# A change to a kernel

A Trainium2 kernel in raw Bass for eight cores. Each change is traced through the code before it is run; then its result is given, and at the end why.

## The inputs

From the reference program:

~~~python
D_MODEL = 1024
BATCH = 8
SEQ = 2048
DEPTH = 2
DEC_BATCH = 128
DEC_SEQ = 8
PAST_LEN = 16384
PAGE_SIZE = 128
MIX = D_MODEL
W_A = MIX // 4
W_B = MIX // 4
W_C = MIX // 4
W_D = MIX - W_A - W_B - W_C
K_A = 3
H_B = 4
DV = W_B // H_B
DK = DV // 2
GATE_RANK = 16
GATE_TAU = 16.0
GLA_CHUNK = 16
K_C = 31
H_D = 4
D_CHUNK = 128
D_FF = 4 * D_MODEL
ALPHA = (2 * DEPTH) ** 0.25
BETA = (8 * DEPTH) ** -0.25
LN_EPS = 1e-5
SEG = (3 * W_A, H_B * DK, H_B * DK, W_B, W_B, GATE_RANK, 2 * W_C, 2 * W_D)
IN_COLS = int(sum(SEG))
SPLIT_AT = tuple(int(s) for s in np.cumsum(SEG)[:-1])
kernel_name = 'hymba_style_conv_gla_conformer_gmlp_step'
def setup_inputs(seed: int = 0) -> dict:
    key = jax.random.key(seed)
    ks = jax.random.split(key, 32)
    def nrm(k, shape, s):
        return jax.random.normal(k, shape, jnp.float32) * s
    return {
        'x_prompt': nrm(ks[0], (BATCH, SEQ, D_MODEL), 1.0),
        'x_sample': nrm(ks[1], (DEC_BATCH, DEC_SEQ, D_MODEL), 1.0),
        'state_conv_a': nrm(ks[2], (DEPTH, DEC_BATCH, K_A - 1, W_A), 1.0),
        'state_gla': nrm(ks[3], (DEPTH, DEC_BATCH, H_B, DK, DV), 0.5),
        'state_conv_c': nrm(ks[4], (DEPTH, DEC_BATCH, K_C - 1, W_C), 0.5),
        'w_in': nrm(ks[5], (DEPTH, D_MODEL, IN_COLS), D_MODEL ** -0.5),
        'a_conv_w': nrm(ks[6], (DEPTH, K_A, W_A), K_A ** -0.5),
        'b_gate_w2': nrm(ks[7], (DEPTH, GATE_RANK, H_B * DK), GATE_RANK ** -0.5),
        'b_gate_b': nrm(ks[8], (DEPTH, H_B * DK), 0.01),
        'b_norm_g': 1.0 + nrm(ks[9], (DEPTH, W_B), 0.01),
        'c_conv_w': nrm(ks[10], (DEPTH, K_C, W_C), K_C ** -0.5),
        'c_conv_b': nrm(ks[11], (DEPTH, W_C), 0.01),
        'c_ln_g': 1.0 + nrm(ks[12], (DEPTH, W_C), 0.01),
        'c_ln_b': nrm(ks[13], (DEPTH, W_C), 0.01),
        'd_ln_g': 1.0 + nrm(ks[14], (DEPTH, W_D), 0.01),
        'd_ln_b': nrm(ks[15], (DEPTH, W_D), 0.01),
        'd_ws': nrm(ks[16], (DEPTH, H_D, D_CHUNK, D_CHUNK), D_CHUNK ** -0.5),
        'd_bs': 1.0 + nrm(ks[17], (DEPTH, H_D, D_CHUNK), 0.01),
        'w_out': nrm(ks[18], (DEPTH, MIX, D_MODEL), BETA * MIX ** -0.5),
        'ln1_g': 1.0 + nrm(ks[19], (DEPTH, D_MODEL), 0.01),
        'ln1_b': nrm(ks[20], (DEPTH, D_MODEL), 0.01),
        'w_ff1': nrm(ks[21], (DEPTH, D_MODEL, D_FF), D_MODEL ** -0.5),
        'w_ff2': nrm(ks[22], (DEPTH, D_FF, D_MODEL), BETA * D_FF ** -0.5),
        'ln2_g': 1.0 + nrm(ks[23], (DEPTH, D_MODEL), 0.01),
        'ln2_b': nrm(ks[24], (DEPTH, D_MODEL), 0.01),
    }
~~~

## The kernel

This version passes the check below. Parts that the changes do not touch are left out, as marked.

~~~python
import numpy as np
import ml_dtypes
from contextlib import ExitStack
import concourse.bass as bass
import concourse.mybir as mybir
from concourse.bass_utils import run_bass_kernel_spmd
F32 = mybir.dt.float32
BF16 = mybir.dt.bfloat16
ALU = mybir.AluOpType
AF = mybir.ActivationFunctionType
AX = mybir.AxisListType
DEPTH = 2
ALPHA = float((2 * DEPTH) ** 0.25)
EPS = 1e-5
NCV = 77
NSB = 4
SMP = 2
NBLK = NSB * DEPTH
NACC = 9
WCOLS = 4224
ON_DVE = (1, 3, 5)
MT = [(1024, 1552), (512, 1024), (0, 512), (1552, 2064), (2064, 2576)]
def layer(k):
    return k // NSB
def has_sample(k):
    return k % NSB == SMP
def is_last(k):
    return k % NSB == NSB - 1
def nchunks(k):
    return 5 if has_sample(k) else 4
def toks(k):
    return [(0, 512, "p")] + ([(512, 128, "s")] if has_sample(k) else [])
def pairs(k):
    return [(0, 2), (2, 2)] + ([(4, 1)] if has_sample(k) else [])
def gid(k, c):
    return 16 if c == 4 else (k % NSB) * 4 + c
def acc_seq(k, c):
    return 4 * k + sum(1 for q in range(k) if has_sample(q)) + c
MORDER = [0, 1, 2, 4, 3]
PLAIN = list(range(2, 18))
AHEAD = [2, 3, 6, 4, 5, 7, 10, 8, 9, 11, 14, 12, 13, 15, 16, 17]
def ff_tiles(k):
    return PLAIN if has_sample(k) else AHEAD
FRING = [("m", 0, ti) for ti in MORDER[2:]] + [("f", k, j) for k in range(NBLK) for j in ff_tiles(k)]
MRING = [("m", 0, 0), ("m", 0, 1), ("f", 0, 0), ("f", 0, 1)]
for _k in range(1, NBLK):
    MRING += [("m", _k, ti) for ti in MORDER] + [("f", _k, 0), ("f", _k, 1)]
PLACE = {t: ("fr", i) for i, t in enumerate(FRING)}
PLACE.update({t: ("mr", i) for i, t in enumerate(MRING)})
DEPTH_OF = {"fr": 3, "mr": 2}
def tile_before(tile):
    ring, i = PLACE[tile]
    j = i - DEPTH_OF[ring]
    return None if j < 0 else (FRING if ring == "fr" else MRING)[j]
def tile_after(tile):
    ring, i = PLACE[tile]
    lst = FRING if ring == "fr" else MRING
    j = i + DEPTH_OF[ring]
    return lst[j] if j < len(lst) else None
def image_of(tile):
    kind, k, j = tile
    return layer(k) * 23 + (j if kind == "m" else 5 + j)
def last_use(tile):
    kind, k, j = tile
    if kind == "m":
        t = len(toks(k)) - 1
        return {0: ("g", k, 1, t), 1: ("k", k, t), 2: ("ab", k, 1, t), 3: ("ca", k, 1, t), 4: ("du", k, 1, t)}[j]
    if j < 2:
        return ("op", k, nchunks(k) - 1, j)
    q, r = divmod(j - 2, 4)
    if r < 2:
        return ("up", k, q, r * 4 + 3, len(toks(k)) - 1)
    return ("dn", k, q, r - 2, nchunks(k) - 1)
def first_stage(tile):
    kind, k, j = tile
    if kind == "m":
        return {0: ("lr", k), 1: ("ah", k, 0), 2: ("ac", k, 0), 3: ("cg", k, 0), 4: ("dv", k, 0)}[j]
    if j < 2:
        return ("op", k, 0, j)
    q, r = divmod(j - 2, 4)
    return ("up", k, q, r * 4) if r < 2 else ("dn", k, q, r - 2, 0)
def last_stage(tile):
    kind, k, j = tile
    if kind == "m":
        return {0: ("g", k, 1), 1: ("k", k), 2: ("ab", k, 1), 3: ("ca", k, 1), 4: ("du", k, 1)}[j]
    if j < 2:
        return ("op", k, nchunks(k) - 1, j)
    q, r = divmod(j - 2, 4)
    return ("up", k, q, r * 4 + 3) if r < 2 else ("dn", k, q, r - 2, nchunks(k) - 1)
PE_US = {"turn": 0.45, "lr": 1.73, "v": 1.75, "gate": 0.87, "g": 1.73, "ah": 1.73, "q": 1.73, "k": 1.73, "ktr": 0.25,
         "ac": 1.73, "ab": 1.73, "aconv": 0.65, "sc": 0.25, "ds": 0.11, "go": 0.25, "gt": 0.25, "cg": 1.73, "ca": 1.73,
         "cconv": 6.7, "csum": 0.87, "dv": 1.75, "du": 1.73, "sp": 0.45, "op": 1.73, "tr": 0.45, "up": 1.73, "dn": 1.73,
         "sg": 0.5, "sd": 0.25, "si": 0.15}
def us_of(stage):
    t = PE_US.get(stage[0], 0.0)
    if has_sample(stage[1]) and stage[0] in ("lr", "g", "ah", "q", "k", "ac", "ab", "cg", "ca", "du", "up"):
        t *= 1.25
    if stage[0] == "cconv" and stage[2] == 1:
        t = 1.8
    return t
def room_of(stage):
    if stage[0] in ("pause", "cpad"):
        return 4.0 if stage[0] == "pause" else 3.0
    if stage[0] in ("sd", "sg"):
        return 2.0
    if stage[0] == "turn":
        return 3.5
    return max(us_of(stage), 0.7) if us_of(stage) else 0.0
def mixer_stages(k):
    s = has_sample(k)
    out = []
    if s:
        out += [("aload", k)]
    n = nchunks(k)
    if k < 2:
        out += [("pause", k), ("x0", k, 0)]
        for c in range(n):
            out += ([("x0", k, c + 1)] if c + 1 < n else []) + [("turn", k, c)]
    else:
        for c in range(n):
            out += ([("pause", k)] if c == 0 else []) + [("turn", k, c)] + ([("xr", k, c + 2)] if c + 2 < n else [])
    if k % NSB == 0:
        out += [("mcon", k), ("dw", k)]
    out += [("lr", k), ("v", k, 0), ("gate", k), ("v", k, 1)]
    if s:
        out += [("v", k, 2)]
    out += [("g", k, 0), ("scan", k), ("g", k, 1), ("ah", k, 0), ("ah", k, 1), ("q", k), ("k", k)] + ([("ahist", k)] if s else [])
    out += [("ac", k, 0), ("kmask", k), ("ac", k, 1), ("ktr", k), ("ab", k, 0), ("ab", k, 1), ("sc", k, 0), ("ds", k, 0), ("aconv", k, 0), ("aconv", k, 1)]
    if s or is_last(k):
        out += [("aout", k)]
    out += [("sc", k, 1), ("ds", k, 1), ("dv", k, 0), ("go", k, 0)] + ([("dw2", k)] if k % NSB == 0 else [])
    out += [("sc", k, 2), ("ds", k, 2), ("dv", k, 1), ("go", k, 1), ("gn", k, 0), ("sc", k, 3), ("ds", k, 3)]
    if s:
        out += [("s0", k), ("dv", k, 2)]
    out += [("dn1", k), ("du", k, 0), ("du", k, 1), ("gnb", k, 0), ("go", k, 2), ("dn2", k), ("gt", k, 0), ("go", k, 3), ("gn", k, 1)]
    if is_last(k):
        out += [("gout", k)]
    if s:
        out += [("sp", k, 0), ("sp", k, 1), ("sp", k, 2), ("sc", k, 4), ("gnb", k, 1), ("gt", k, 1), ("sgm", k, 0), ("sgm", k, 1)]
        for r in range(4):
            out += [("sg", k, r)] + ([("sgm", k, r + 2)] if r < 2 else [])
        out += [("si", k), ("gn", k, 2), ("cpad", k), ("gnb", k, 2), ("gt", k, 2), ("sdm", k, 0), ("sdm", k, 1)]
        for r in range(4):
            out += [("sd", k, r)] + ([("sdm", k, r + 2)] if r < 2 else [])
        out += [("sout", k), ("cload", k), ("cg", k, 0), ("cg", k, 1), ("ca", k, 0), ("ca", k, 1), ("cst", k)]
    else:
        out += [("cg", k, 0), ("sp", k, 0), ("cg", k, 1), ("sp", k, 1), ("gnb", k, 1), ("ca", k, 0), ("gt", k, 1), ("ca", k, 1)]
    for t in range(len(toks(k))):
        out += [("cconv", k, t, 0), ("cconv", k, t, 1), ("csum", k, t), ("cn", k, t)]
    if s or is_last(k):
        out += [("cout", k)]
    return out
def op_stages(k):
    return [("op", k, c, ch) for c in range(nchunks(k)) for ch in range(2)]
def up_stages(k, q):
    return [("up", k, q, hc) for hc in range(8)]
def dn_stages(k, q):
    return [("dn", k, q, ch, c) for ch in range(2) for c in range(nchunks(k))]
def weave(fs, ms):
    total, mtotal = sum(us_of(x) for x in fs), sum(room_of(x) for x in ms)
    out, done, mdone, prev, j = [], 0.0, 0.0, 0.0, 0
    for x in fs:
        out.append(x)
        done += us_of(x)
        while j < len(ms):
            room = room_of(ms[j])
            if mdone - (0.0 if room else 0.7 * prev) > mtotal * min(1.0, 1.05 * done / total):
                break
            out.append(ms[j])
            mdone += room
            prev = room or prev
            j += 1
    return out + ms[j:]
def mix(xs, ys, first):
    out = xs[:first]
    rest = xs[first:]
    for i in range(max(len(rest), len(ys))):
        out += ys[i:i + 1] + rest[i:i + 1]
    return out
def spread(xs, ys, lead, step):
    out, j, at = [], 0, lead
    for i, x in enumerate(xs):
        out.append(x)
        while j < len(ys) and i + 1 >= at:
            out.append(ys[j])
            j += 1
            at += step
    return out + ys[j:]
def ff_parts(k):
    if has_sample(k):
        return [x for q in range(3) for x in up_stages(k, q) + dn_stages(k, q)], up_stages(k, 3), dn_stages(k, 3)
    u = [up_stages(k, q)[h:h + 4] for q in range(4) for h in (0, 4)]
    d = [dn_stages(k, q) for q in range(4)]
    return u[0] + u[1] + u[2] + d[0] + u[3] + u[4] + d[1] + u[5] + u[6] + d[2], u[7], d[3]
def tail_stages(k):
    _, ups, dn = ff_parts(k)
    if k + 1 == NBLK:
        return ups + dn
    n = nchunks(k + 1)
    return spread(ups, op_stages(k + 1), 1, 0.5) + spread(dn, [("tr", k + 1, c) for c in range(n)], len(dn) - n - 1, 1)
def all_stages():
    first = op_stages(0) + [("tr", 0, c) for c in range(nchunks(0))]
    turns = [x for x in mixer_stages(1) if x[0] in ("pause", "x0", "turn")]
    rest = [x for x in mixer_stages(1) if x not in turns]
    fs = ff_parts(0)[0]
    out = mixer_stages(0) + spread(first[:8], turns, 1, 0.4) + weave(first[8:] + fs[:20], rest) + fs[20:] + tail_stages(0)
    for k in range(1, NBLK):
        fs = ff_parts(k)[0]
        out += (weave(fs, mixer_stages(k + 1)) if k + 1 < NBLK else fs) + tail_stages(k)
    return out
def with_followers(stages):
    todo, out, now = [], [], 0.0
    def later(us, *stage):
        todo.append((now + us, len(out) + len(todo), stage))
    later(0.0, "ln", 0, 0)
    later(0.0, "ln", 0, 1)
    for c in range(min(NACC, len(CHUNKS))):
        later(0.0 if c < 4 else 20.0, "al", *CHUNKS[c])
    for i, j in enumerate([0, 1] + ff_tiles(0)):
        later(8.0 * i, "wy", 0, j)
    for s in stages:
        while todo and min(todo)[0] <= now:
            x = min(todo)
            todo.remove(x)
            out.append(x[2])
        due = []
        if s[0] == "tr":
            due = [("n0", s[1], 0, s[2]), ("n1", s[1], s[2]), ("n1b", s[1], s[2]), ("nc", s[1], s[2])]
        elif s[0] in ("x0", "op") and acc_seq(s[1], s[2]) >= NACC:
            k, c = CHUNKS[acc_seq(s[1], s[2]) - NACC]
            due = [("n0", k, 1, c), ("n2", k, c), ("n2b", k, c)]
        for x in sorted(todo):
            if x[2] in due:
                todo.remove(x)
                out.append(x[2])
        out.append(s)
        now += us_of(s)
        k = s[1]
        if s[0] == "op" and s[3]:
            later(0.9, "n0", k, 0, s[2])
            later(2.0, "n1", k, s[2])
            later(4.5, "n1b", k, s[2])
            if s[2] < 2:
                later(4.6, "nc", k, s[2])
        elif s[0] == "dn" and s[2] == 3 and s[3]:
            c = s[4]
            later(0.9, "n0", k, 1, c)
            later(2.0, "n2", k, c)
            later(4.5, "n2b", k, c)
            later(7.0, "st", k, c)
            a = acc_seq(k, c) + NACC
            if a < len(CHUNKS):
                later(11.0, "al", *CHUNKS[a])
            if c == nchunks(k) - 1 and k == NSB - 1:
                later(9.0, "ln", k + 1, 1)
        if s[0] == "tr" and s[2] + 2 < nchunks(k):
            later(0.0, "nc", k, s[2] + 2)
        if s[0] == "tr" and s[2] >= nchunks(k) - 2 and 1 <= k < NBLK - 1:
            later(0.0, "xr", k + 1, s[2] - nchunks(k) + 2)
        if s[0] == "tr" and s[2] == nchunks(k) - 1 and k == NSB - 1:
            later(1.0, "ln", k + 1, 0)
    while todo:
        x = min(todo)
        todo.remove(x)
        out.append(x[2])
    return out
def with_transfers(stages):
    first, last = {}, {}
    for t in PLACE:
        first.setdefault(first_stage(t), []).append(t)
        last.setdefault(last_stage(t), []).append(t)
    out = [("wl", t[1], t) for t in [("m", 0, 0), ("m", 0, 1)] + FRING[:3]]
    for s in stages:
        for t in first.get(s, ()):
            if t[0] == "m" and t[1] == 0:
                out.append(("ws", 0, t))
        out.append(s)
        for t in last.get(s, ()):
            if tile_after(t):
                out.append(("wl", tile_after(t)[1], tile_after(t)))
        if s[0] == "dn" and 0 < s[1] < NSB and s[4] == 1:
            i = (s[1] - 1) * 8 + s[2] * 2 + s[3]
            if i < 23:
                out.append(("wx", s[1], i))
    return out
CHUNKS = [(k, c) for k in range(NBLK) for c in range(nchunks(k))]
STAGES = with_transfers(with_followers(all_stages()))
ROWS = [({"x0": "turn", "xr": "turn", "nc": "tr"}[s[0]],) + s[1:] for s in STAGES if s[0] in ("x0", "xr", "nc")]
ROW_SEQ = {s: i for i, s in enumerate(ROWS)}
class Tally:
    def __init__(self, known=None):
        self.known = known
        self.now = {}
        self.mark = {}
        self.where = {}
        self.turn = {}
    def up(self, name, key, by, value=None):
        assert (name, key) not in self.mark, (name, key)
        self.now[name] = self.mark[name, key] = value or self.now.get(name, 0) + by
    def at(self, name, key):
        return self.known.mark[name, key] if self.known else 1
class Port:
    def __init__(self, e, sems):
        self.e = e
        self.sems = sems
        self.seen = {}
    def wait_ge(self, name, value):
        if self.seen.get(name, 0) < value:
            self.e.wait_ge(self.sems(name), value)
            self.seen[name] = value
class Buf:
    def __init__(self, t, pstride, off, n):
        self.t = t
        self.pstride = pstride
        self.off = off
        self.n = n
    def ap(self, off, dims, parts=128, p0=0):
        return bass.AP(self.t, p0 * self.pstride + self.off + off, [[self.pstride, parts]] + [list(d) for d in dims])
    def c(self, c0, n, parts=128, p0=0):
        return self.ap(c0, [[1, n]], parts, p0)
    def sub(self, lo, n):
        return Buf(self.t, self.pstride, self.off + lo, n)
class Region:
    def __init__(self, t, size):
        self.h = {BF16: t, F32: t.bitcast(F32)}
        self.size = size
        self.top = 0
    def at(self, top):
        self.top = top
        return self
    def take(self, n, dt):
        esz = 4 if dt == F32 else 2
        b0 = (self.top + 63) // 64 * 64
        self.top = b0 + n * esz
        assert self.top <= self.size, ("region", self.top, self.size)
        return Buf(self.h[dt], self.size // esz, b0 // esz, n)
class Scratch:
    def __init__(self, r1, r2, k):
        s = has_sample(k)
        self.NT = NT = 640 if s else 512
        NCH = NT // 128
# ... lines 342 to 373 left out
        LC = self.LC = 30 + 512 + (16 * 38 if s else 0)
# ... lines 375 to 392 left out
        LA = self.LA = 2 + 512 + (160 if s else 0)
# ... lines 394 to 408 left out
def DAP(t, off, dims):
    return bass.AP(t, off, [list(d) for d in dims])
def write_program(tally):
    nc = bass.Bass("TRN2", target_bir_lowering=False)
    def din(name, shape, dt=F32):
        return nc.dram_tensor(name, shape, dt, kind="ExternalInput")
    def dout(name, shape):
        return nc.dram_tensor(name, shape, F32, kind="ExternalOutput")
    def dint(name, shape, dt):
        return nc.dram_tensor(name, shape, dt, kind="Internal")
# ... lines 419 to 448 left out
    with st:
        made = {}
        def sems(name):
            if name not in made:
                made[name] = st.enter_context(nc.semaphore(name))
            return made[name]
        def up(name, *key):
            tally.up(name, key, 1)
            return sems(name), 1
        def up16(name, *key):
            tally.up(name, key, 16)
            return sems(name), 16
        def at(name, *key):
            return name, tally.at(name, key)
        def mk(name, n, dt):
            return Buf(st.enter_context(nc.sbuf_tensor("s_" + name, [128, n], dt)), n, 0, n)
        NTX = 640
# ... lines 466 to 496 left out
        r1 = Region(st.enter_context(nc.sbuf_tensor("scr1", [128, R1 // 2], BF16)), R1)
        r2 = Region(st.enter_context(nc.sbuf_tensor("scr2", [128, R2 // 2], BF16)), R2)
        scr = [Scratch(r1, r2, k) for k in range(NBLK)]
        pst = st.enter_context(nc.psum_tensor("pst", [128, 4096], F32))
# ... lines 501 to 503 left out
        POOLS = {"M": (0, 3), "G": (3, 1), "F": (4, 4)}
        taken = {p: 0 for p in POOLS}
        def take(pe, *key):
            pool = {"up": "F", "dn": "F", "go": "G"}.get(key[0], "M")
            b0, n = POOLS[pool]
            i, b = taken[pool] // n, b0 + taken[pool] % n
            taken[pool] += 1
            if i:
                pe.wait_ge("free%d" % b, i)
            tally.where[key], tally.turn[key] = b, i + 1
            return bank_b[b] if key[0] in ("turn", "ktr", "gt", "tr") else bank_f[b]
        def full(*key):
            return up("full%d" % tally.where[key], *key)
        def bank_no(*key):
            return (tally.known or tally).where.get(key, 0)
        def bank(*key):
            return (bank_b if key[0] in ("turn", "ktr", "gt", "tr") else bank_f)[bank_no(*key)]
        def got(*key):
            return at("full%d" % bank_no(*key), *key)
        def free(*key):
            name = "free%d" % bank_no(*key)
            tally.up(name, key, 1, tally.turn[key])
            return sems(name), 1
        def read(*key):
            return at("free%d" % bank_no(*key), *key)
        def mixed(k):
            return got("op", k, nchunks(k) - 1, 1)
        def slot_of(tile):
            r, i = PLACE[tile]
            d = DEPTH_OF[r]
            return "%s%d" % (r, i % d), ring[r][i % d]
        def landed(tile):
            return at(("c" if tile[:2] == ("m", 0) else "") + slot_of(tile)[0], tile)
        def wbuf(tile):
            return slot_of(tile)[1]
        def wcols(tile):
            if tile[0] == "m":
                return MT[tile[2]][1] - MT[tile[2]][0]
            return 512
        def wsrc(l, tile):
            kind, _, j = tile
            if kind == "m":
                c0, c1 = MT[j]
                return DAP(win_d, l * 1024 * 2576 + c0, [[2576, 128], [128 * 2576, 8], [1, c1 - c0]])
            if j < 2:
                return DAP(wout_d, l * 1024 * 1024 + 512 * j, [[1024, 128], [128 * 1024, 8], [1, 512]])
            q, r = divmod(j - 2, 4)
            if r < 2:
                return DAP(wff1_d, l * 1024 * 4096 + 512 * (2 * q + r), [[4096, 128], [128 * 4096, 8], [1, 512]])
            return DAP(wff2_d, l * 4096 * 1024 + q * 1024 * 1024 + (r - 2) * 512, [[1024, 128], [128 * 1024, 8], [1, 512]])
        def wimg(tile):
            n = wcols(tile)
            return DAP(wc_d, image_of(tile) * 128 * WCOLS, [[WCOLS, 128], [1, 8 * n]])
        def acc(k, c):
            return accr[acc_seq(k, c) % NACC]
        def hidden(k, q, hc, t0, n):
            h = 8 * q + hc
            return hbuf.c((h % 8) * NTX + t0, n) if has_sample(k) else hbuf.c((h % 12) * 512 + t0, n)
        def stat(k, w, c):
            return fst.sub((w * 5 + c) * 16, 16)
        def xin(k, c):
            return rows[ROW_SEQ["turn", k, c] % 2]
        def castb(k, c):
            return rows[ROW_SEQ["tr", k, c] % 2]
        def cv(l, col):
            return cvec.c(l * NCV + col, 1)
        def tview(buf, base, n, kind):
            return buf.ap(base, [[1, n]]) if kind == "p" else buf.ap(base, [[8, 16], [1, 8]])
        def cview(buf, j, L, H, n, kind, shift=0):
            return buf.ap(j * L + shift, [[1, n]]) if kind == "p" else buf.ap(j * L + H + 512 + shift, [[H + 8, 16], [1, 8]])
        def tensor(pe):
            def mms(out, pieces, start=True, stop=True, **kw):
                for i, (lhsT, rhs) in enumerate(pieces):
                    ins = pe.e.matmul(out, lhsT, rhs, start=start and i == 0, stop=stop and i == len(pieces) - 1, **kw)
                return ins
            def project(stage, k, tile, c0, cn, *key):
                n = wcols(tile)
                w = wbuf(tile)
                for t, (t0, tn, kind) in enumerate(toks(k)):
                    b = take(pe, stage, k, *key, t)
                    pe.wait_ge(*landed(tile))
                    for c in range(t0 // 128, (t0 + tn) // 128):
                        pe.wait_ge(*read("turn", k, c))
                    mms(b.c(0, tn, parts=cn), [(w.ap(kc * n + c0, [[1, cn]]), xbM.c(kc * NTX + t0, tn)) for kc in range(8)]
                        ).then_inc(*full(stage, k, *key, t))
            def project_rows(stage, k, tile, c0, p):
                n = wcols(tile)
                w = wbuf(tile)
                c, m = pairs(k)[p]
                b = take(pe, stage, k, p)
                pe.wait_ge(*landed(tile))
                for i in range(m):
                    pe.wait_ge(*read("turn", k, c + i))
                    ins = mms(b.c(i * 256, 256), [(xbM.c(kc * NTX + (c + i) * 128, 128), w.ap(kc * n + c0, [[1, 256]])) for kc in range(8)])
                ins.then_inc(*full(stage, k, p))
            for stage, k, *a in STAGES:
                l, s = layer(k), scr[k]
                NT, XS = s.NT, NTX
                if stage == "turn":
# ... lines 603 to 608 left out
                    else:
                        pe.wait_ge(*at("xrow%d" % (ROW_SEQ["turn", k, c] % 2), k, c))
                    for fc in range(8):
                        ins = pe.e.transpose(b.c(fc * 128, 128), xin(k, c).c(fc * 128, 128), identb.c(0, 128))
                    ins.then_inc(*full("turn", k, c))
                elif stage == "lr":
                    project("lr", k, ("m", k, 0), 512, 16)
# ... lines 616 to 746 left out
                elif stage == "cconv":
# ... lines 748 to 754 left out
                    mms(tview(b, 0, tn, kind), [(diagC.c((j * 31 + i) * 128, 128), cview(s.gCb, j, s.LC, 30, tn, kind, i)) for i in range(31)]
                        ).then_inc(*full("cconv", k, t, j))
                elif stage == "csum":
                    t, = a
# ... lines 759 to 785 left out
                elif stage == "op":
                    c, ch = a
                    b = take(pe, "op", k, c, ch)
                    w = wbuf(("f", k, ch))
                    pe.wait_ge(*landed(("f", k, ch)))
                    t = 0 if c < 4 else 1
                    for j in range(2):
# ... lines 793 to 795 left out
                    pe.wait_ge(*at("yd", k, c // 2))
                    mms(b.c(0, 512), [(ymix.c(kc * XS + c * 128, 128), w.c(kc * 512, 512)) for kc in range(8)]).then_inc(*full("op", k, c, ch))
                elif stage == "tr":
                    c, = a
                    b = take(pe, "tr", k, c)
                    pe.wait_ge(*at("castb", k, c))
                    for fc in range(8):
                        ins = pe.e.transpose(b.c(fc * 128, 128), castb(k, c).c(fc * 128, 128), identb.c(0, 128))
                    ins.then_inc(*full("tr", k, c))
                elif stage == "up":
                    q, hc = a
                    w = wbuf(("f", k, 2 + 4 * q + hc // 4))
                    pe.wait_ge(*landed(("f", k, 2 + 4 * q + hc // 4)))
                    for t, (t0, tn, kind) in enumerate(toks(k)):
                        b = take(pe, "up", k, q, hc, t)
                        for c in range(t0 // 128, (t0 + tn) // 128):
                            pe.wait_ge(*read("tr", k, c))
                        mms(b.c(0, tn), [(w.c(kc * 512 + (hc % 4) * 128, 128), xbF.c(kc * NTX + t0, tn)) for kc in range(8)]
                            ).then_inc(*full("up", k, q, hc, t))
                elif stage == "dn":
                    q, ch, c = a
                    b = take(pe, "dn", k, q, ch, c)
                    w = wbuf(("f", k, 4 + 4 * q + ch))
                    pe.wait_ge(*landed(("f", k, 4 + 4 * q + ch)))
                    for hc in range(8):
                        pe.wait_ge(*at("hid_v" if hc in ON_DVE else "hid_a", k, q, hc, 0 if c < 4 else 1))
                        ins = pe.e.matmul(b.c(0, 512), hidden(k, q, hc, c * 128, 128), w.c(hc * 512, 512), start=hc == 0, stop=hc == 7)
                    ins.then_inc(*full("dn", k, q, ch, c))
        def scalar(act):
            act.e.dma_start(out=cmask.c(0, 768), in_=cmask_d.ap()).then_inc(*up16("consts"))
# ... lines 826 to 830 left out
            hid = [[], []]
            def square_sums(k, w, c, ch):
                a = acc(k, c).sub(ch * 512, 512)
                act.wait_ge(*(read("dn", k, 3, ch, c) if w else read("op", k, c, ch)))
                if squared:
                    act.wait_ge(*at("sq", *squared[-1]))
                squared.append((k, w, c, ch))
                act.e.activation(junk.c(0, 512), a.c(0, 512), AF.Square, accum_out=stat(k, w, c).c(2 + ch, 1)).then_inc(*up("sq", k, w, c, ch))
            for stage, k, *a in STAGES:
                l, s = layer(k), scr[k]
                NT, XS = s.NT, NTX
                if stage == "x0":
                    c, = a
                    act.wait_ge(*at("acl%d" % (acc_seq(k, c) % NACC), k, c))
                    if ROW_SEQ["turn", k, c] >= 2:
                        act.wait_ge(*got(*ROWS[ROW_SEQ["turn", k, c] - 2]))
                    act.e.activation(xin(k, c).c(0, 512), acc(k, c).c(0, 512), AF.Copy).then_inc(*up("x0a", k, c))
                elif stage == "turn" and a[0] % 2 == 0:
                    c, = a
                    act.wait_ge(*got("turn", k, c))
                    act.e.activation(xbM.ap(c * 128, [[NTX, 8], [1, 128]]), bank("turn", k, c).ap(0, [[128, 8], [1, 128]]), AF.Copy
                                     ).then_inc(*free("turn", k, c))
                elif stage == "lr":
                    if k:
# ... lines 855 to 863 left out
                elif stage == "gate":
# ... lines 865 to 869 left out
                    for t, (t0, tn, kind) in enumerate(toks(k)):
                        act.wait_ge(*read("gate", k, t))
                        act.e.activation(s.B3.c(t0, tn), s.B3.c(t0, tn), AF.Ln, bias=1.0, scale=1.0).then_inc(*up("ln", k, t))
                elif stage == "scan":
                    for t, (t0, tn, kind) in enumerate(toks(k)):
# ... lines 875 to 883 left out
                elif stage in ("ah", "ab"):
                    j, = a
                    if stage == "ah" and j == 0 and k:
                        act.wait_ge(*at("yd", k - 1, len(pairs(k - 1)) - 1))
                    for t, (t0, tn, kind) in enumerate(toks(k)):
                        act.wait_ge(*got(stage, k, j, t))
# ... lines 890 to 936 left out
                elif stage == "dv":
                    p, = a
                    c, m = pairs(k)[p]
                    for j in range(2):
                        act.wait_ge(*read("aconv", k, j, len(toks(k)) - 1))
                    for w in ([0] if is_last(k) else []) + ([1] if has_sample(k) else []):
                        act.wait_ge(*at("aout%d" % w, k))
# ... lines 944 to 964 left out
                elif stage == "cconv":
                    t, j = a
                    tn = toks(k)[t][1]
                    act.wait_ge(*got("cconv", k, t, j))
                    act.wait_ge(*read("ca", k, 1, len(toks(k)) - 1))
                    if t:
                        act.wait_ge(*at("yc", k, t - 1, 1))
                    act.e.activation(s.cv32.c(j * 512, tn), bank("cconv", k, t, j).c(0, tn), AF.Identity, bias=cv(l, 71 + j), scale=1.0
                                     ).then_inc(*free("cconv", k, t, j))
                    act.wait_ge(*read("cconv", k, t, j))
                    act.e.activation(s.csq.c(j * 512, tn), s.cv32.c(j * 512, tn), AF.Square).then_inc(*up("csq", k, t, j))
                elif stage == "cn":
# ... lines 977 to 1003 left out
                elif stage == "nc":
                    c, = a
                    act.wait_ge(*got(*ROWS[ROW_SEQ["tr", k, c] - 2]))
                    act.wait_ge(*at("nx", k, 0, c))
                    act.e.activation(castb(k, c).c(0, 1024), acc(k, c).c(0, 1024), AF.Copy).then_inc(*up("castb", k, c))
                elif stage == "tr" and a[0] % 2 == 0:
                    c, = a
                    act.wait_ge(*got("tr", k, c))
                    act.e.activation(xbF.ap(c * 128, [[NTX, 8], [1, 128]]), bank("tr", k, c).ap(0, [[128, 8], [1, 128]]), AF.Copy
                                     ).then_inc(*free("tr", k, c))
                elif stage == "up":
                    q, hc = a
# ... lines 1016 to 1027 left out
        def vector(dve):
# ... lines 1029 to 1040 left out
            def norm_sums(k, w, c):
                f = stat(k, w, c)
                dve.wait_ge(*(read("dn", k, 3, 1, c) if w else read("op", k, c, 1)))
                dve.e.tensor_scalar(f.c(12, 1), f.c(0, 1), f.c(1, 1), 1.0 / 1024.0, ALU.add, ALU.mult).then_inc(*up("nm", k, w, c))
                dve.wait_ge(*at("sq", k, w, c, 1))
                dve.e.tensor_scalar(f.c(15, 1), f.c(2, 1), f.c(3, 1), 1.0 / 1024.0, ALU.add, ALU.mult).then_inc(*up("nq", k, w, c))
                dve.wait_ge(*at("nm", k, w, c))
                dve.e.tensor_scalar(f.c(13, 1), f.c(12, 1), f.c(12, 1), EPS, ALU.mult, ALU.subtract).then_inc(*up("ne", k, w, c))
                dve.wait_ge(*at("ne", k, w, c))
                dve.wait_ge(*at("nq", k, w, c))
                dve.e.tensor_tensor(f.c(13, 1), f.c(15, 1), f.c(13, 1), ALU.subtract).then_inc(*up("nv", k, w, c))
            def norm_rows(k, w, c):
                f, x, g = stat(k, w, c), acc(k, c), lngs[w]
                dve.wait_ge(*at("lng%d" % w, layer(k)))
                dve.wait_ge(*at("nv", k, w, c))
                dve.e.scalar_tensor_tensor(x.c(0, 1024), x.c(0, 1024), f.c(12, 1), g.c(0, 1024), ALU.subtract, ALU.mult).then_inc(*up("nb", k, w, c))
                dve.wait_ge(*at("nb", k, w, c))
                dve.wait_ge(*at("nr", k, w, c))
                dve.e.scalar_tensor_tensor(x.c(0, 1024), x.c(0, 1024), f.c(14, 1), g.c(1024, 1024), ALU.mult, ALU.add).then_inc(*up("nx", k, w, c))
            for stage, k, *a in STAGES:
                l, s = layer(k), scr[k]
                NT, XS = s.NT, NTX
                if stage == "x0":
                    c, = a
                    dve.wait_ge(*at("acl%d" % (acc_seq(k, c) % NACC), k, c))
                    if ROW_SEQ["turn", k, c] >= 2:
                        dve.wait_ge(*got(*ROWS[ROW_SEQ["turn", k, c] - 2]))
                    dve.e.tensor_copy(xin(k, c).c(512, 512), acc(k, c).c(512, 512)).then_inc(*up("x0v", k, c))
                elif stage == "mcon":
# ... lines 1070 to 1084 left out
                elif stage == "turn" and a[0] % 2:
                    c, = a
                    dve.wait_ge(*got("turn", k, c))
                    dve.e.tensor_copy(xbM.ap(c * 128, [[NTX, 8], [1, 128]]), bank("turn", k, c).ap(0, [[128, 8], [1, 128]])).then_inc(*free("turn", k, c))
                elif stage == "v":
                    p, = a
# ... lines 1091 to 1096 left out
                elif stage == "scan":
                    for t, (t0, tn, kind) in enumerate(toks(k)):
                        dve.wait_ge(*at("ln", k, t))
                        for c in range(t0 // 128, (t0 + tn) // 128):
                            ins = dve.e.tensor_tensor_scan(s.B4.c(c * 128, 128), (onesb if c < 4 else rmask).c(0, 128), s.B3.c(c * 128, 128), 0.0,
# ... lines 1102 to 1127 left out
                elif stage == "ac":
                    j, = a
                    if k % NSB:
                        dve.wait_ge(*at("stA", k - 1, j))
                    dve.wait_ge(*read("ah", k, j, 0))
                    dve.e.tensor_copy(s.gAb.c(j * s.LA, 2), stA.c((l * 2 + j) * 2, 2)).then_inc(*up("gAh", k, j))
                    for t, (t0, tn, kind) in enumerate(toks(k)):
                        dve.wait_ge(*got("ac", k, j, t))
                        dve.wait_ge(*read("ah", k, j, t))
                        pb = bank("ac", k, j, t)
                        h = s.ac32.sub(j * NT + t0, tn)
# ... lines 1139 to 1299 left out
                elif stage == "cconv":
                    t, j = a
                    tn = toks(k)[t][1]
                    dve.wait_ge(*read("cconv", k, t, j))
                    dve.wait_ge(*read("ca", k, 1, len(toks(k)) - 1))
                    dve.e.tensor_copy(s.cb16.c(j * 512, tn), s.cv32.c(j * 512, tn)).then_inc(*up("cb16", k, t, j))
                elif stage == "cn":
# ... lines 1307 to 1322 left out
                elif stage == "op":
                    c, ch = a
                    x = acc(k, c).sub(ch * 512, 512)
                    dve.wait_ge(*at("acl%d" % (acc_seq(k, c) % NACC), k, c))
                    dve.wait_ge(*got("op", k, c, ch))
                    dve.e.scalar_tensor_tensor(x.c(0, 512), x.c(0, 512), ALPHA, bank("op", k, c, ch).c(0, 512), ALU.mult, ALU.add,
                                               accum_out=stat(k, 0, c).c(ch, 1)).then_inc(*free("op", k, c, ch))
                elif stage in ("n1", "n2"):
                    norm_sums(k, int(stage == "n2"), *a)
                elif stage in ("n1b", "n2b"):
                    norm_rows(k, int(stage == "n2b"), *a)
                elif stage == "tr" and a[0] % 2:
                    c, = a
                    dve.wait_ge(*got("tr", k, c))
                    dve.e.tensor_copy(xbF.ap(c * 128, [[NTX, 8], [1, 128]]), bank("tr", k, c).ap(0, [[128, 8], [1, 128]])).then_inc(*free("tr", k, c))
                elif stage == "up" and a[1] in ON_DVE:
                    q, hc = a
# ... lines 1340 to 1343 left out
                elif stage == "dn":
                    q, ch, c = a
                    x = acc(k, c).sub(ch * 512, 512)
                    dve.wait_ge(*(read("dn", k, q - 1, ch, c) if q else at("castb", k, c)))
                    dve.wait_ge(*got("dn", k, q, ch, c))
                    if q < 3:
                        ins = dve.e.scalar_tensor_tensor(x.c(0, 512), x.c(0, 512), 1.0 if q else ALPHA, bank("dn", k, q, ch, c).c(0, 512), ALU.mult, ALU.add)
                    else:
                        ins = dve.e.scalar_tensor_tensor(x.c(0, 512), x.c(0, 512), 1.0, bank("dn", k, q, ch, c).c(0, 512), ALU.mult, ALU.add,
                                                         accum_out=stat(k, 1, c).c(ch, 1))
                    ins.then_inc(*free("dn", k, q, ch, c))
        def gpsimd(pool):
            pool.wait_ge(*at("nh"))
            for stage, k, *a in STAGES:
                s = scr[k]
                if stage == "wl" and k == 0 and a[0][0] == "m":
                    tile, = a
                    n, name = wcols(tile), slot_of(tile)[0]
                    pool.e.dma_start(out=wbuf(tile).ap(0, [[n, 8], [1, n]]), in_=wsrc(0, tile)).then_inc(*up16("c" + name, tile))
                elif stage == "xr":
                    c, = a
                    i = ROW_SEQ["turn", k, c]
                    pool.wait_ge(*got(*ROWS[i - 2]))
                    if layer(k):
                        x = [x for x in CHUNKS if gid(*x) == gid(k, c)][0]
                        pool.wait_ge(*at("acs%d" % (acc_seq(*x) % NACC), *x))
                        src = DAP(x2_d, gid(k, c) * 128 * 1024, [[1024, 128], [1, 1024]])
                    else:
                        src = xs_d.ap() if c == 4 else DAP(xp_d, gid(k, c) * 128 * 1024, [[1024, 128], [1, 1024]])
                    pool.e.dma_start(out=xin(k, c).c(0, 1024), in_=src).then_inc(*up16("xrow%d" % (i % 2), k, c))
                elif stage == "wy":
                    j, = a
                    pool.e.dma_start(out=DAP(wc_d, (5 + j) * 128 * WCOLS, [[WCOLS, 128], [512, 8], [1, 512]]), in_=wsrc(0, ("f", 0, j))
                                     ).then_inc(*up16("wx%d" % (5 + j), 0))
                elif stage == "wx":
                    i, = a
                    tile = ("m", 4, i) if i < 5 else ("f", 4, i - 5)
                    n = wcols(tile)
                    pool.wait_ge(*got("dn", k, i % 8 // 2, i % 2, 1))
                    pool.e.dma_start(out=DAP(wc_d, (23 + i) * 128 * WCOLS, [[WCOLS, 128], [n, 8], [1, n]]), in_=wsrc(1, tile)).then_inc(*up16("wx%d" % i, 1))
                elif stage == "dw":
                    l = layer(k)
                    if l:
                        pool.wait_ge(*at("yd", k - 1, len(pairs(k - 1)) - 1))
                    pool.e.dma_start(out=wsT.ap(0, [[128, 8], [1, 128]]), in_=DAP(dwst_d, l * 8 * 128 * 128, [[128, 128], [128 * 128, 8], [1, 128]])
                                     ).then_inc(*up16("dwst", l))
                elif stage == "gn":
                    p, = a
                    m = pairs(k)[p][1]
                    pool.wait_ge(*at("gvar", k, p))
                    pool.e.tensor_tensor(s.ss.c(16 * p + 8, m * 4), s.ss.c(16 * p, m * 4), cNH.c(0, m * 4), ALU.pow).then_inc(*up("grs", k, p))
                elif stage == "dn1":
                    n = nchunks(k)
                    pool.wait_ge(*at("dvar", k))
                    pool.e.tensor_tensor(s.rsd.c(0, n), s.rsd.c(n, n), cNH.c(0, n), ALU.pow).then_inc(*up("drs", k))
                elif stage in ("n1", "n2"):
                    c, = a
                    w = int(stage == "n2")
                    f = stat(k, w, c)
                    pool.wait_ge(*at("nv", k, w, c))
                    pool.e.tensor_tensor(f.c(14, 1), f.c(13, 1), cNH.c(0, 1), ALU.pow).then_inc(*up("nr", k, w, c))
        def sync(sp):
            for stage, k, *a in STAGES:
                l, s = layer(k), scr[k]
                if stage == "al":
                    c, = a
                    n = acc_seq(k, c)
                    name = "%d" % (n % NACC)
                    if n >= NACC:
                        sp.wait_ge(*at("acs" + name, *CHUNKS[n - NACC]))
                    if l:
                        kk = [x for x in CHUNKS if gid(*x) == gid(k, c)][0]
                        sp.wait_ge(*at("acs%d" % (acc_seq(*kk) % NACC), *kk))
                        src = DAP(x2_d, gid(k, c) * 128 * 1024, [[1024, 128], [1, 1024]])
                    else:
# ... lines 1419 to 1424 left out
                elif stage == "dw":
                    if l:
                        sp.wait_ge(*at("yd", k - 1, len(pairs(k - 1)) - 1))
                    sp.e.dma_start(out=dlng.c(0, 512), in_=DAP(dln_d, l * 512, [[0, 128], [1, 512]])).then_inc(*up16("dconst", l, 0))
                    sp.e.dma_start(out=dbias.ap(0, [[128, 4], [1, 128]]), in_=DAP(dbt_d, l * 4 * 128 * 128, [[128, 128], [128 * 128, 4], [1, 128]])
# ... lines 1430 to 1454 left out
                elif stage == "aload":
                    sp.wait_ge(*at("yd", k - 1, len(pairs(k - 1)) - 1))
                    sp.e.dma_start(out=s.stast.ap(0, [[1, 256]], parts=32), in_=DAP(sta_d, l * 32 * 256, [[256, 32], [1, 256]])).then_inc(*up16("sta", k))
                elif stage == "aout":
# ... lines 1459 to 1507 left out
            for name in ["acs%d" % i for i in range(NACC)] + ["aout0", "aout1", "ngp", "ngs", "ncp", "ncs", "nvs"]:
                sp.wait_ge(name, (tally.known or tally).now[name])
        with nc.Block() as block:
            block.tensor(lambda e: tensor(Port(e, sems)))
# ... lines 1512 to 1516 left out
def build_program():
    tally = Tally()
    write_program(tally)
    return write_program(Tally(tally))
# ... lines 1521 to 1535 left out
    def fm(v, nchunk):
        return np.asarray(v, np.float32).reshape(nchunk, 128).T
# ... lines 1538 to 1554 left out
def _dbt(inp):
    bs = np.asarray(inp["d_bs"], np.float32)
    out = np.zeros((2, 2, 2, 128, 128), np.float32)
    for l in range(2):
        for j in range(2):
            for gg in range(2):
                out[l, 0, j, 64 * gg:64 * gg + 64, :] = bs[l, 2 * j + gg][None, :]
                out[l, 1, j, 64 * gg:64 * gg + 64, :] = np.tile(bs[l, 2 * j + gg, :8], 16)[None, :]
    return np.ascontiguousarray(out.reshape(8, 128, 128))
def _dwst(inp):
    ws = np.asarray(inp["d_ws"], np.float32)
    out = np.zeros((2, 2, 4, 128, 128), np.float32)
    out[:, 0] = ws.transpose(0, 1, 3, 2)
    blk = ws[:, :, :8, :8].transpose(0, 1, 3, 2)
    for q in range(16):
        out[:, 1, :, 8 * q:8 * q + 8, 8 * q:8 * q + 8] = blk
    return np.ascontiguousarray(out.reshape(16, 128, 128))
_NC_CACHE = {}
# ... lines 1573 to 1594 left out
def kernel(**inp):
# ... lines 1596 to 1601 left out
    R = res.results
# ... lines 1603 to 1614 left out
~~~

## The check

Each version is built for the chip and then run in the instruction-level simulator with its race detector on. The run must end, and the outputs must be finite and agree with the reference within bounds. A version can fail by a data race, a semaphore race, a deadlock, NaN or inf, wrong values, a read of memory that it has not written, or a refusal by the build. The simulator fills memory that was never written with NaN and refuses most reads of bytes that still belong to an earlier tile. The race detector takes semaphore waits and drains, with what follows from them, as order. Queue order serves between TensorE's matmuls and transposes, except in the row-tile case below; on another engine it does not order a compute instruction's write after an earlier compute instruction's read, whatever the distance. It also counts as data races, when nothing orders them, two engines on one PSUM bank and 32-partition quadrant, reads included; two matmuls from different row tiles of one tiling mode into one bank and quadrant; and two Pool instructions in which different Q7 cores both read or both write the same 16 partitions, the cores being counted from each operand's start partition. A wait on an engine's compute instruction covers its earlier compute instructions. Most reads of SBUF or PSUM bytes last written under another tensor's name are refused, padding included.

## Change 1, to the kernel above

~~~diff
--- before.py
+++ after.py
@@ -42,9 +42,10 @@
 def ff_tiles(k):
     return PLAIN if has_sample(k) else AHEAD
 FRING = [("m", 0, ti) for ti in MORDER[2:]] + [("f", k, j) for k in range(NBLK) for j in ff_tiles(k)]
-MRING = [("m", 0, 0), ("m", 0, 1), ("f", 0, 0), ("f", 0, 1)]
-for _k in range(1, NBLK):
-    MRING += [("m", _k, ti) for ti in MORDER] + [("f", _k, 0), ("f", _k, 1)]
+MRING = [("m", 0, 0), ("m", 0, 1), ("f", 0, 0), ("f", 0, 1)] + [("m", 1, ti) for ti in MORDER]
+for _k in range(2, NBLK + 1):
+    _m = [("m", _k, ti) for ti in MORDER] if _k < NBLK else []
+    MRING += _m[:1] + [("f", _k - 1, 0), ("f", _k - 1, 1)] + _m[1:]
 PLACE = {t: ("fr", i) for i, t in enumerate(FRING)}
 PLACE.update({t: ("mr", i) for i, t in enumerate(MRING)})
 DEPTH_OF = {"fr": 3, "mr": 2}
@@ -120,7 +121,7 @@
         for c in range(n):
             out += ([("pause", k)] if c == 0 else []) + [("turn", k, c)] + ([("xr", k, c + 2)] if c + 2 < n else [])
     if k % NSB == 0:
-        out += [("mcon", k), ("dw", k)]
+        out += [("mcon", k)] + ([("dw", k)] if k else [])
     out += [("lr", k), ("v", k, 0), ("gate", k), ("v", k, 1)]
     if s:
         out += [("v", k, 2)]
@@ -151,7 +152,7 @@
         out += [("cout", k)]
     return out
 def op_stages(k):
-    return [("op", k, c, ch) for c in range(nchunks(k)) for ch in range(2)]
+    return [("op", k, c, ch) for ch in range(2) for c in range(nchunks(k))]
 def up_stages(k, q):
     return [("up", k, q, hc) for hc in range(8)]
 def dn_stages(k, q):
@@ -192,32 +193,45 @@
     u = [up_stages(k, q)[h:h + 4] for q in range(4) for h in (0, 4)]
     d = [dn_stages(k, q) for q in range(4)]
     return u[0] + u[1] + u[2] + d[0] + u[3] + u[4] + d[1] + u[5] + u[6] + d[2], u[7], d[3]
-def tail_stages(k):
-    _, ups, dn = ff_parts(k)
-    if k + 1 == NBLK:
-        return ups + dn
-    n = nchunks(k + 1)
-    return spread(ups, op_stages(k + 1), 1, 0.5) + spread(dn, [("tr", k + 1, c) for c in range(n)], len(dn) - n - 1, 1)
 def all_stages():
-    first = op_stages(0) + [("tr", 0, c) for c in range(nchunks(0))]
-    turns = [x for x in mixer_stages(1) if x[0] in ("pause", "x0", "turn")]
-    rest = [x for x in mixer_stages(1) if x not in turns]
-    fs = ff_parts(0)[0]
-    out = mixer_stages(0) + spread(first[:8], turns, 1, 0.4) + weave(first[8:] + fs[:20], rest) + fs[20:] + tail_stages(0)
-    for k in range(1, NBLK):
-        fs = ff_parts(k)[0]
-        out += (weave(fs, mixer_stages(k + 1)) if k + 1 < NBLK else fs) + tail_stages(k)
+    fs, ups, dn = ff_parts(0)
+    m0, m1 = mixer_stages(0), mixer_stages(1)
+    turns = [x for x in m1 if x[0] in ("x0", "turn")]
+    i = m0.index(("cconv", 0, 0, 0))
+    out = m0[:i] + spread(m0[i:], turns, 1, 0.4) + op_stages(0)
+    m1 = [x for x in m1 if x not in turns]
+    out += spread(m1[:9], [("tr", 0, c) for c in range(nchunks(0))], 6, 1) + weave(fs[:20], m1[9:])
+    for k in range(NBLK):
+        if k:
+            fs, ups, dn = ff_parts(k)
+        else:
+            fs = fs[20:]
+        ms = []
+        if k + 2 < NBLK:
+            ms = mixer_stages(k + 2)
+            i = ms.index(("ah", k + 2, 0))
+            ms = ms[:i] + op_stages(k + 1) + ms[i:]
+        elif k + 1 < NBLK:
+            ms = [("pause", k), ("pause", k)] + op_stages(k + 1)
+        out += weave(fs, ms) + ups
+        n = nchunks(k + 1) if k + 1 < NBLK else 0
+        out += spread(dn, [("tr", k + 1, c) for c in range(n)], len(dn) - n - 1, 1)
     return out
 def with_followers(stages):
     todo, out, now = [], [], 0.0
     def later(us, *stage):
         todo.append((now + us, len(out) + len(todo), stage))
-    later(0.0, "ln", 0, 0)
-    later(0.0, "ln", 0, 1)
-    for c in range(min(NACC, len(CHUNKS))):
-        later(0.0 if c < 4 else 20.0, "al", *CHUNKS[c])
+    later(0.0, "dw", 0)
+    for c in range(4):
+        later(0.0, "al", 0, c)
+    for t in [("m", 0, 0), ("m", 0, 1)] + FRING[:3]:
+        later(0.0, "ws", 0, t)
+    for c in range(4, NACC):
+        later(20.0, "al", *CHUNKS[c])
+    later(40.0, "ln", 0, 0)
+    later(90.0, "ln", 0, 1)
     for i, j in enumerate([0, 1] + ff_tiles(0)):
-        later(8.0 * i, "wy", 0, j)
+        later(8.0 * i if i < 2 else 16.0 + 11.0 * (i - 2), "wy", 0, j)
     for s in stages:
         while todo and min(todo)[0] <= now:
             x = min(todo)
@@ -225,7 +239,7 @@
             out.append(x[2])
         due = []
         if s[0] == "tr":
-            due = [("n0", s[1], 0, s[2]), ("n1", s[1], s[2]), ("n1b", s[1], s[2]), ("nc", s[1], s[2])]
+            due = [(a, s[1]) + z + (c,) for c in range(s[2] + 2) for a, z in (("n0", (0,)), ("n1", ()), ("n1b", ()), ("nc", ()))]
         elif s[0] in ("x0", "op") and acc_seq(s[1], s[2]) >= NACC:
             k, c = CHUNKS[acc_seq(s[1], s[2]) - NACC]
             due = [("n0", k, 1, c), ("n2", k, c), ("n2b", k, c)]
@@ -240,7 +254,7 @@
             later(0.9, "n0", k, 0, s[2])
             later(2.0, "n1", k, s[2])
             later(4.5, "n1b", k, s[2])
-            if s[2] < 2:
+            if s[2] < 2 and not k:
                 later(4.6, "nc", k, s[2])
         elif s[0] == "dn" and s[2] == 3 and s[3]:
             c = s[4]
@@ -253,12 +267,15 @@
                 later(11.0, "al", *CHUNKS[a])
             if c == nchunks(k) - 1 and k == NSB - 1:
                 later(9.0, "ln", k + 1, 1)
+        if s == ("up", k, 3, 7) and k + 1 < NBLK:
+            later(0.0, "nc", k + 1, 0)
+            later(0.1, "nc", k + 1, 1)
         if s[0] == "tr" and s[2] + 2 < nchunks(k):
             later(0.0, "nc", k, s[2] + 2)
-        if s[0] == "tr" and s[2] >= nchunks(k) - 2 and 1 <= k < NBLK - 1:
-            later(0.0, "xr", k + 1, s[2] - nchunks(k) + 2)
-        if s[0] == "tr" and s[2] == nchunks(k) - 1 and k == NSB - 1:
-            later(1.0, "ln", k + 1, 0)
+        if s[0] == "tr" and s[2] >= nchunks(k) - 2 and k + 2 < NBLK:
+            later(0.0, "xr", k + 2, s[2] - nchunks(k) + 2)
+        if s == ("op", NSB - 1, nchunks(NSB - 1) - 1, 1):
+            later(12.0, "ln", NSB, 0)
     while todo:
         x = min(todo)
         todo.remove(x)
@@ -269,20 +286,28 @@
     for t in PLACE:
         first.setdefault(first_stage(t), []).append(t)
         last.setdefault(last_stage(t), []).append(t)
-    out = [("wl", t[1], t) for t in [("m", 0, 0), ("m", 0, 1)] + FRING[:3]]
+    use, now = {}, 0.0
     for s in stages:
         for t in first.get(s, ()):
-            if t[0] == "m" and t[1] == 0:
-                out.append(("ws", 0, t))
+            use[t] = now
+        now += us_of(s)
+    out, todo, now = [("wl", t[1], t) for t in [("m", 0, 0), ("m", 0, 1)] + FRING[:3]], [], 0.0
+    for s in stages:
+        while todo and min(todo)[0] <= now:
+            todo.sort()
+            t = todo.pop(0)[1]
+            out.append(("wl", t[1], t))
         out.append(s)
+        now += us_of(s)
         for t in last.get(s, ()):
             if tile_after(t):
-                out.append(("wl", tile_after(t)[1], tile_after(t)))
-        if s[0] == "dn" and 0 < s[1] < NSB and s[4] == 1:
-            i = (s[1] - 1) * 8 + s[2] * 2 + s[3]
+                todo.append((max(now, use[tile_after(t)] - 16.0), tile_after(t)))
+        if s[0] == "dn" and 0 < s[1] < NSB and s[2:] in CASTS_AT:
+            i = (s[1] - 1) * 8 + CASTS_AT.index(s[2:])
             if i < 23:
                 out.append(("wx", s[1], i))
     return out
+CASTS_AT = [(0, 0, 3), (0, 1, 1), (0, 1, 3), (1, 0, 1), (1, 0, 3), (1, 1, 1), (1, 1, 3), (2, 0, 1)]
 CHUNKS = [(k, c) for k in range(NBLK) for c in range(nchunks(k))]
 STAGES = with_transfers(with_followers(all_stages()))
 ROWS = [({"x0": "turn", "xr": "turn", "nc": "tr"}[s[0]],) + s[1:] for s in STAGES if s[0] in ("x0", "xr", "nc")]
@@ -1379,7 +1404,7 @@
                     i, = a
                     tile = ("m", 4, i) if i < 5 else ("f", 4, i - 5)
                     n = wcols(tile)
-                    pool.wait_ge(*got("dn", k, i % 8 // 2, i % 2, 1))
+                    pool.wait_ge(*got("dn", k, *CASTS_AT[i % 8]))
                     pool.e.dma_start(out=DAP(wc_d, (23 + i) * 128 * WCOLS, [[WCOLS, 128], [n, 8], [1, n]]), in_=wsrc(1, tile)).then_inc(*up16("wx%d" % i, 1))
                 elif stage == "dw":
                     l = layer(k)
~~~

### Trace

1. Hunks, in order.
- `MRING`: moves `("f", k-1, 0/1)` behind `("m", k, 0)`; weight slots mr0 and mr1.
- `mixer_stages`: drops `("dw", 0)`.
- `op_stages`: loops `ch` outside `c`; M banks 0-2, `acc`, `stat`.
- `all_stages`: runs mixer k+2 beside feed-forward k, with `op(k+1)` before `("ah", k+2, 0)`.
- `with_followers`: moves `dw`, `ws`, `al`, `ln`, `wy`, `nc` and `xr`.
- `with_transfers`: emits `wl` up to 16 us before first use; `wx` follows `CASTS_AT`.
- Pool's `wx` wait becomes `got("dn", k, *CASTS_AT[i % 8])`.

2. MRING. It starts m00, m01, f00, f01, m10, m11, m12, m14, m13, m20, f10, f11, m21. Depth 2 means that f11 takes the slot of m20. `last_stage` of m20 is `("g", 2, 1)`, and the ops are inserted at the index of `("ah", 2, 0)`, after `g 1`.
m21 takes the slot of f10, last used by `("op", 1, 3, 0)`; with `ch` outside, that comes before every `ch=1` op and before `ah`. m22 takes the slot of f11, finished by `("op", 1, 3, 1)`, before `ac`. At the end f70 and f71 follow m74 and m73, whose users belong to mixer 7. Each slot's old user precedes its new first user. Closed.

3. Does delayed `wl` ever come after its consumer? `use[t]` and `now` are sums over the same list in the same order, and the due time is `max(now, use - 16)`, at most `use[t]` by step 2. The loop pops due entries before `out.append(s)`, so the load is in STAGES before the first use. FRING order and its feed-forward order are unchanged. Closed.

4. `op_stages`. `mixed(k)` is `got("op", k, nchunks(k)-1, 1)`, still the last op. `norm_sums` waits `read("op", k, c, 1)`, and the Vector increment there covers the earlier `ch=0` accumulator. `square_sums` waits per half. Closed.

5. Accumulator slots. `op(k+1)` now runs while `acc(k)` is live: 4+4 or 4+5 chunks, at most NACC=9. For k=1, `op(2,4)` has sequence 12, slot 3, whose previous user is sequence 3, chunk (0,3). `al` waits on `acs3` for that chunk, and its issue follows `dn(0,3,1,3)` by 11 us, after `st` at 7. Iteration 1 is later. The last block's sequences 30-33 reuse 21-24; chunk 24 is (5,3), stored before iteration 6 reaches `op(7)`. Closed.

6. `stat` has no block index, and `op(k+1)` may now come before `dn(k,0)`. Could columns of block k be overwritten early? Vector's `nm`, `ne`, `nv` and `nb` are each waited for. Pool writes column 14 after `nv(k+1)`, a Vector increment that covers the earlier `nx(k)`. Scalar writes columns 2 and 3 after `read("op", k+1, c, ch)`, a later Vector instruction than `nq(k)`. `dn(k)` touches the w=1 columns. Closed.

7. Row buffers, by ROWS. Sequences 0-3 are turn(0), 4-7 turn(1), 8-11 tr(0), 12-16 turn(2), 17-20 tr(1). `x0(1,0)` at 4 waits for turn(0,2).
`nc(0,2)` follows `tr(0,0)`, and its wait is ROWS[8], tr(0,0). `xr(2,0)` at 12 follows `tr(0,2)` and waits ROWS[10], that same transpose. `nc(1,0)` at 17 is emitted after `("up", 0, 3, 7)` and waits ROWS[15]=turn(2,3), inside the weave that already ended. The enlarged `due` list can pull `nc(k,c+1)` before `tr(k,c)`; its wait is `tr(k,c-1)`, or for `c` 0 a row of another block. No wait points forward. Closed.

8. Does `nc(k+1,0)` wait on a later norm? It needs `nx`, from `n1b`, 4.5 us of counted PE time after `op(k+1,0,1)`. That op lies in the weave. At least four `up` stages, 6.9 us, stand before `up(k,3,7)` is done, so `n1b` precedes it. `due` also forces norms before each `tr`. Closed.

9. Layer 1 moved earlier: mixer 4 is in iteration 2. `xr(4,0)` follows `tr(2,3)` at the end of iteration 1 and waits for the store of (0,0) from iteration 0. Tiles `("m", 4, 0..4)` are `wx` 0-4, cast at k=1. f40 and f41 are 5 and 6, also k=1; the last, 22, is cast at k=3 on `CASTS_AT[6]=(1,1,3)`, before feed-forward 4. `s[2:]` has the same three elements as the new Pool wait. `ln(4,0)` comes 12 us after the last `op(3)`, after its `n1b`, and before `op(4)`. The body of `ln` on sync is left out. Closed on order.

10. Start-up. `dw(0)` has no Pool wait beyond `nh`; its sync branch skips the `yd` wait because `l` is 0. `ws` is emitted for the five first tiles after `al` 0-3; the Pool `wl` entries precede it. `wy` reaches 181 us for tile 17; mixer 0 with `op(0)` takes about 74 us, `m1[:9]` about 15, the first woven part about 80, and tile 17 belongs to `dn(0,3,1)`, after mixer 2. `ln(0,0)` at 40 us precedes `n1b(0,0)` at about 70. Is the body of `ws` printed? It is left out. Its producers precede it. Closed.

11. The new overlap: `lr`, `v`, `gate`, `g` of k+2 now precede `op(k+1)` on TensorE. If Scalar's `lr` waited on `mixed(k+1)`, the three M banks (`lr`, `v`, `gate`, then `lr`'s bank again) would lock. The lines under `if k:` are left out. The printed waits of `ah`, `dw` and `aload` against block k-1 name `yd`, which is signalled before these stages.
`ymix`'s writers after `ah` stay behind `op(k+1)` in TensorE order; `xbM` is rewritten by `turn` only after a transpose whose increment covers the earlier projections.

12. A second question there: formerly `got("v")` implied `op(k-1)`, so scratch written by `v` and `gate` was ordered behind `cn(k-1)` for free. That implication is gone. Whether `Scratch` lets those buffers share bytes with `cv32` or `csq`, and what `v` waits for, is in left-out lines. The printed `ah` wait on `yd` is explicit although the old order already implied it, which suggests that the waits were written per buffer. The question stays open without a fault on the printed lines.

13. `tr(0,c)` in `spread(m1[:9], ..., 6, 1)` falls after `g 0`, `scan`, `g 1` and `ah 0`; `xbF` is first read by `up(0,0,0)` afterwards, under `read("tr", k, c)`. In later blocks `tr(k+1)` lies inside the last `dn` run, after every `up(k)`, and its `got` covers those reads.

14. Weighing. No printed wait is left without an earlier producer, and no slot is reused before its last reader. The riskiest access is the scratch write by `v`, `gate` and `g` of block k+2 before `op(k+1)`. Its deciding lines are unseen; the explicit `act.wait_ge(*at("yd", k - 1, len(pairs(k - 1)) - 1))` in `ah` is the closest printed guard. The forecast is a pass, with a race in that scratch, or a deadlock through `lr`, as the remaining risk.

Verdict before the run: it passes the check (chance of passing: 63 in 100).

### Result

The version passed the check.

## Why change 1 passed

A near version deadlocked:

~~~text
DeadlockException: Deadlock detected!
simulate(): machine quiescent with 5 timeline(s) still parked — deadlock:
  Core 0: PE waits for ACT, ACT waits for DVE, DVE waits for PE.
  Core 0: PE is stuck at I-625 (EventSemaphore, just before kernel.py:827): castb (Sem130) is 1 and must be >= 3. ACT I-11302 (Activation, kernel.py:1032) would add 1, but comes 1 instruction after I-11301, where ACT is stuck; 32 more instructions would add to it.
[cut]
~~~

From that version to this one:

~~~diff
--- before.py
+++ after.py
@@ -200,5 +200,6 @@
     i = m0.index(("cconv", 0, 0, 0))
     out = m0[:i] + spread(m0[i:], turns, 1, 0.4) + op_stages(0)
-    out += weave([("tr", 0, c) for c in range(nchunks(0))] + fs[:20], [x for x in m1 if x not in turns])
+    m1 = [x for x in m1 if x not in turns]
+    out += spread(m1[:9], [("tr", 0, c) for c in range(nchunks(0))], 6, 1) + weave(fs[:20], m1[9:])
     for k in range(NBLK):
         if k:
@@ -239,5 +240,5 @@
         due = []
         if s[0] == "tr":
-            due = [("n0", s[1], 0, s[2]), ("n1", s[1], s[2]), ("n1b", s[1], s[2]), ("nc", s[1], s[2])]
+            due = [(a, s[1]) + z + (c,) for c in range(s[2] + 2) for a, z in (("n0", (0,)), ("n1", ()), ("n1b", ()), ("nc", ()))]
         elif s[0] in ("x0", "op") and acc_seq(s[1], s[2]) >= NACC:
             k, c = CHUNKS[acc_seq(s[1], s[2]) - NACC]
~~~

The place most easily broken is the start of block 0's `tr` stages.

Near version: `tr(0,0)` directly followed the last `op(0,3,1)` (time T). `nc(0,2)` was queued at T+0.45, ahead of `nc(0,1)` at T+1.14 and `n1b(0,2)` at T+2.77. The old `due` pulled only chunk 1's followers before `tr(0,1)`. So `nc(0,1)` raised `castb` to 3, behind `nc(0,2)`.
- PE, at `tr(0,1)`, waits for `castb` 3.
- ACT, at `nc(0,2)`, waits for `nx`.
- DVE, before `n1b(0,2)`, likely sits in its own `tr(0,1)` branch, waiting for PE.

The message shows this: `castb` "is 1 and must be >= 3", PE on ACT on DVE on PE. It does not name the DVE instruction.

Here `spread(m1[:9], ..., 6, 1)` puts 7.83 us of PE work before `tr(0,0)`, so every norm is queued first. Even without that work, `for c in range(s[2] + 2)` would pull `nc(0,1)` before `tr(0,0)`, hence before `nc(0,2)`. Whether either edit alone suffices is not run.

The deciding rule is in the code: each engine walks `STAGES` in order, and a wait holds all that follows. The Trainium skill's TensorE page calls the ScalarE and VectorE queues strict FIFO.

On a chip. No chip run of this version is shown, and a pass in the simulator leaves that open.

The trace in hindsight. The forecast was right. Steps 7, 8 and 13 carry it, but only in part: step 13 places `tr(0,c)` correctly and step 7 notices the larger `due`, yet as a risk. None traces `nc(0,2)` against `n1b(0,2)` and DVE's `tr(0,1)`; step 8 computes times only for `nc(k+1,0)`, and its closing sentence on `due` does not follow block 0.

Step 10: "`m1[:9]` about 15" is 13.09 with its four `tr`. "`n1b(0,0)` at about 70" is 69.19 + 4.5 = 73.7. Neither changes its conclusion.

Step 12's per-buffer inference rests on left-out lines. Steps 9 and 10 leave the bodies of `ln` and `ws` unseen. The pass settles, for the simulator, the `lr` deadlock and scratch race doubts of steps 11 and 12.

To carry over. When a static schedule is reordered, check that each engine's list queues the producers of every cast before any stage that waits on a later count of that semaphore, following the followers' computed times and the list that pulls them forward.
